# A change to a kernel

A Trainium2 kernel in Tile. Each change is traced through the code before it is run; then its result is given, and at the end why.

## The inputs

From the reference program:

~~~python
D_MODEL = 1024
BATCH = 1
SEQ = 512
DEPTH = 2
DEC_BATCH = 8
DEC_SEQ = 4
PAST_LEN = 4096
PAGE_SIZE = 128
N_MIXERS = 2
POOL_WINDOWS = (2, 4, 8, 16)
POOL_GROUPS = len(POOL_WINDOWS)
POOL_GROUP_DIM = D_MODEL // POOL_GROUPS
POOL_CTX = max(POOL_WINDOWS) - 1
N_HEADS = 8
HEAD_K = 128
HEAD_V = D_MODEL // N_HEADS
F_DIM = N_HEADS * HEAD_K
V_DIM = N_HEADS * HEAD_V
GLA_CHUNK = 64
D_FF = 2816
CONV_W = 3
N_POOL = (DEPTH + 1) // 2
N_HGRN = DEPTH // 2
EPS = 1e-6
kernel_name = "hybrid_pool_hgrn2_convffn_step"
_drawn_inputs = setup_inputs
def setup_inputs(seed: int = 0) -> dict:
    key = jax.random.key(seed)
    ks = jax.random.split(key, 24)
    f32 = jnp.float32
    nrm = lambda k, shape, s: jax.random.normal(k, shape, f32) * s
    return {
        "x_prompt": nrm(ks[0], (BATCH, SEQ, D_MODEL), 1.0),
        "x_sample": nrm(ks[1], (DEC_BATCH, DEC_SEQ, D_MODEL), 1.0),
        "state_pool": nrm(ks[2], (N_POOL, DEC_BATCH, POOL_CTX, D_MODEL), 1.0),
        "state_hgrn": nrm(ks[3], (N_HGRN, DEC_BATCH, N_HEADS, HEAD_K, HEAD_V), 0.5),
        "state_ffn_conv": nrm(ks[4], (DEPTH, DEC_BATCH, CONV_W - 1, 2 * D_FF), 1.0),
        "norm_mix_pre": 1.0 + nrm(ks[5], (DEPTH, D_MODEL), 0.05),
        "norm_mix_post": 1.0 + nrm(ks[6], (DEPTH, D_MODEL), 0.05),
        "norm_ffn_pre": 1.0 + nrm(ks[7], (DEPTH, D_MODEL), 0.05),
        "norm_ffn_post": 1.0 + nrm(ks[8], (DEPTH, D_MODEL), 0.05),
        "pool_w": nrm(ks[9], (N_POOL, POOL_GROUPS, POOL_GROUP_DIM, POOL_GROUP_DIM), POOL_GROUP_DIM ** -0.5),
        "pool_scale": 1.0 + nrm(ks[10], (N_POOL, D_MODEL), 0.1),
        "hgrn_w_in": nrm(ks[11], (N_HGRN, D_MODEL, 2 * F_DIM + 2 * V_DIM), D_MODEL ** -0.5),
        "hgrn_lb_logits": nrm(ks[12], (DEPTH, F_DIM), 0.5),
        "hgrn_gnorm": 1.0 + nrm(ks[13], (N_HGRN, HEAD_V), 0.05),
        "hgrn_w_out": nrm(ks[14], (N_HGRN, V_DIM, D_MODEL), V_DIM ** -0.5),
        "ffn_w_up": nrm(ks[15], (DEPTH, D_MODEL, 2 * D_FF), D_MODEL ** -0.5),
        "ffn_conv_w": nrm(ks[16], (DEPTH, CONV_W, 2 * D_FF), 0.5),
        "ffn_conv_b": nrm(ks[17], (DEPTH, 2 * D_FF), 0.02),
        "ffn_w_down": nrm(ks[18], (DEPTH, D_FF, D_MODEL), D_FF ** -0.5),
    }
def setup_inputs(seed=0):
    import zlib
    import numpy as np
    out = dict(_drawn_inputs(seed))
    spreads = {}
    factors = {}
    for name, (base, spread) in spreads.items():
        noise = np.random.default_rng([zlib.crc32(name.encode()), seed]).standard_normal(out[name].shape)
        drawn = base * np.exp(spread * noise) if base else spread * noise
        out[name] = __import__('jax').numpy.asarray(drawn.astype(out[name].dtype))
    for name, factor in factors.items():
        out[name] = (out[name] * factor).astype(out[name].dtype)
    return out
~~~

## The kernel

This version passes the check below. Parts that the changes do not touch are left out, as marked.

~~~python
from contextlib import ExitStack
import numpy as np
import concourse.bacc as _bacc
import concourse.bass as bass
import concourse.tile as _tile
from concourse import mybir as _mybir
from concourse._compat import with_exitstack
from concourse.bass_utils import run_bass_kernel_spmd
F32 = _mybir.dt.float32
F32R = _mybir.dt.float32r
I32 = _mybir.dt.int32
AF = _mybir.ActivationFunctionType
ALU = _mybir.AluOpType
P = 128
D = 1024
KT = 8
SEQ = 512
NB = 8
NL = 4
NS = NB * NL
TOK = SEQ + NS
HP = SEQ // 2
HS = NS // 2
HT = TOK // 2
HV = (slice(0, HP), slice(HP, TOK))
WIN = (2, 4, 8, 16)
CTX = 15
FF = 2816
NPAIR = FF // P
NH = 8
EPS = 1e-6
PARTS = (8, 7, 7)
LEVELS = (1, 2, 4, 8, 16, 32, 64)
BANDW = tuple(P + w - 1 for w in WIN)
BOFF = tuple(sum(BANDW[:i]) for i in range(4))
BTOT = sum(BANDW)
BFIX = sum(WIN)
UW = 2 + SEQ + NB * 6
GRP_D = 4
COLD = 7.0
PW = ((0, 0), (0, 1), (1, 0), (1, 1))
DW = (3, 9)
PACE = 0.3
MERGE = 4
BLKW = 16
CUTS = ((0, 1), (1, 2), (2, 3), (3, 4), (4, 6), (6, 8))
POOLK = (0, 1, 2, 3)
HK = (0, 0, 0, 3, 5, 7, 27, 39)
GRP_U = 6
RS_SEED, RS_S = 1595561600.0, 0.99995631
RS_A, RS_C = -3.180956322605204, 2.9610539841936094
RS_B, RS_D = -0.6773422020261817, 0.9603053427686068
O_MPRE, O_MPOST, O_FPRE, O_FPOST = 0, 16, 32, 48
O_PSC, O_LB, O_GN = 64, 72, 88
O_CW, O_CB = 89, 89 + 264
NPAR = O_CB + 88
C_ID, C_ONE, C_SB, C_MASK, C_BM = 0, 128, 256, 256 + 192, 256 + 192 + 448
NCST = C_BM + NB
class Plan:
    def __init__(self, tc):
        self.tc, self.ops, self.acc, self.tiles, self.tags = tc, [], {}, {}, {}
    def engine(self, name, eng):
        plan = self
        class Engine:
            def __getattr__(self, op):
                return lambda *a, **k: plan.record(name, getattr(eng, op), op, a, k)
        return Engine()
    @staticmethod
    def area(ap):
        if not hasattr(ap, "tensor"):
            ap = ap[tuple(slice(None) for _ in ap.shape)]
        t, (ps, pn), free = ap.tensor, ap.ap[0], sorted((st, n) for st, n in ap.ap[1:] if n > 1)
        runs, size = [ap.offset % ps], 1
        for st, n in free:
            if st <= size or len(runs) * n > 64:
                size += st * (n - 1)
            else:
                runs = [r + st * q for r in runs for q in range(n)]
        return t, ap.offset // ps, ap.offset // ps + pn, tuple((r, r + size) for r in sorted(runs))
    @staticmethod
    def meet(a, b):
        return a[0][0] < b[-1][1] and b[0][0] < a[-1][1] and any(x < v and u < y for x, y in a for u, v in b)
    @staticmethod
    def within(a, b):
        return all(any(u <= x and y <= v for u, v in b) for x, y in a)
    def hold(self, ap):
        t, p0, p1, runs = self.area(ap)
        w = max(h[0] for h in self.acc[t.name] if h[1] and self.meet(h[5], runs))
        self.held = set(self.ops[w][5])
    def after(self, ap):
        t, p0, p1, runs = self.area(ap)
        self.held = {max(h[0] for h in self.acc[t.name] if h[1] and h[3] < p1 and p0 < h[4] and self.meet(h[5], runs))}
    held = set()
    def record(self, eng, fn, name, args, kw):
# ... lines 95 to 98 left out
        self.held = set()
        for w, ap in [(False, a) for a in ins] + [(True, a) for a in outs]:
            if not hasattr(ap, "tensor") and not hasattr(ap, "tag"):
                continue
            if str(getattr(ap, "space", "")).endswith(bass.MemoryType.DRAM):
# ... lines 104 to 154 left out
    def emit(self):
# ... lines 156 to 162 left out
        for bufs, keys in self.tags.values():
# ... lines 164 to 216 left out
        for _ in range(n):
# ... lines 218 to 235 left out
            lo, e, cand = best
            i = max((c for c in cand if c[0] <= lo + 0.01), key=lambda c: (urgent[c[1]], tail[c[1]], -c[1]))[1]
            at = max(c[0] for c in cand if c[1] == i)
            ready[e].remove(i)
            o = ops[i]
            for k in o[6]:
                if k in opened:
                    continue
                opened.add(k)
                t = self.tiles[k][0]
                open_at[t].remove(min(open_at[t]))
# ... lines 247 to 252 left out
            else:
                end[i] = free[e]
            order.append((at, i))
            for j in succ[i]:
                miss[j] -= 1
                est[j] = max(est[j], end[i] + lat[e, ops[j][0]])
                if not miss[j]:
                    ready[ops[j][0]].append(j)
            for k in o[6]:
                left[k] -= 1
                if not left[k]:
                    last = max(end[x] for x in self.tiles[k][1])
                    open_at[self.tiles[k][0]].append(last + 0.1)
        nc = self.tc.nc
        with self.tc.manual_schedule(engines={e.engine for e in (nc.tensor, nc.vector, nc.scalar, nc.gpsimd, nc.sync)}):
# ... lines 268 to 273 left out
    def fillers(self, order, end):
# ... lines 275 to 279 left out
        stop = max(t for t, i in pe if i in mine)
        others = {i: t for t, i in order if i in mine and ops[i][0] != "PE"}
        lo = min((max(end[j] for j in ops[i][5]) for i in others), default=stop)
        hi = max((end[i] for i in others), default=stop) + 0.3
        out, last = [], min(t for t, i in pe if i in mine)
        for t, i in pe:
            at = last
            while at + 0.13 < min(t, stop):
                if at + 0.13 < lo or at > hi:
                    out.append((at, -1))
                at += 0.22 if at < COLD else 0.115
            last = max(last, end[i])
        last = max(end[i] for t, i in pe if i <= self.fill2)
        for t, i in pe:
            if i > self.fill2:
                while last + 0.13 < t:
                    out.append((last, -2))
                    last += 0.115
                last = end[i]
        return out
    filler = None
@with_exitstack
def trunk_step(ctx: ExitStack, tc: _tile.TileContext, xT, xp, xs, spool, s0, fctx, par, gb0, cst, bands,
               pw, wup, wdn, win, wout, yT, o_pp, o_ps, o_hp, o_hs, o_ff):
    nc = tc.nc
    plan = Plan(tc)
    PE, DVE, ACT, POOL, SP = (plan.engine(*e) for e in (
        ("PE", nc.tensor), ("DVE", nc.vector), ("ACT", nc.scalar), ("POOL", nc.gpsimd), ("SP", nc.sync)))
    one = ctx.enter_context(tc.tile_pool(name="one", bufs=1))
    big = ctx.enter_context(tc.tile_pool(name="big", bufs=1))
    tp = ctx.enter_context(tc.tile_pool(name="tp", bufs=24))
    wp = ctx.enter_context(tc.tile_pool(name="wp", bufs=3))
    rp = ctx.enter_context(tc.tile_pool(name="rp", bufs=2))
    sm = ctx.enter_context(tc.tile_pool(name="sm", bufs=4))
    psp = ctx.enter_context(tc.tile_pool(name="psp", bufs=2, space=bass.MemoryType.PSUM))
    pap = ctx.enter_context(tc.tile_pool(name="pap", bufs=4, space=bass.MemoryType.PSUM))
    def tt(shape=(P, TOK), dt=F32):
        return tp.tile(list(shape), dt, tag="t", name="t")
    def kslot(dt, shape=(P, TOK)):
        return tp.tile(list(shape), dt, tag="k", name="k", bufs=KT)
    def ps2():
        return psp.tile([P, 2, 512], F32, tag="ps", name="ps")
    def ps1():
        return pap.tile([P, 512], F32, tag="pa", name="pa")
    stream = []
    up_i, dn_i = {}, {}
    def add_ffn(li):
        p0 = 0
        for pi, n in enumerate(PARTS):
            for j in range(p0, p0 + n):
                up_i[li, j] = len(stream)
                stream.append((wup[li, j], KT))
                up_i[li, NPAIR + j] = len(stream)
                stream.append((wup[li, NPAIR + j], KT))
            for o in range(KT):
                dn_i[li, pi, o] = len(stream)
                stream.append((wdn[pi][li, o], n))
            p0 += n
    hin_i, hout_i = {}, {}
# ... lines 339 to 342 left out
    for h in range(NH):
        hgrn_order.append(("g", h))
    for kind, h in hgrn_order:
        hin_i[kind, h] = len(stream)
        stream.append((win["qfig".index(kind) * NH + h], KT))
    for o in range(KT):
        hout_i[o] = len(stream)
        stream.append((wout[o], KT))
    add_ffn(1)
    bases = (0, min(hin_i.values()), min(up_i[1, j] for j in range(2 * NPAIR)))
    def on_pool(i, c):
        return (i, c) in PW
    def by_dma(i):
        return any(DW[0] <= i - b < DW[1] for b in bases[1:])
# ... lines 357 to 359 left out
    def ensure(upto):
        while nxt[0] <= min(upto, len(stream) - 1):
            i = nxt[0]
            nxt[0] += 1
            src, kc = stream[i]
            if not by_dma(i):
                raw = tt((P, 512)) if kc * P <= 512 else wp.tile([P, KT * P], F32, tag="raw", name="raw")
                SP.dma_start(raw[:, 0:kc * P], src)
            chunks = []
            for c0 in range(0, kc, 4):
                n = min(4, kc - c0) * P
                if i in special:
                    sp, q = special[i]
                    wh, wl = sp[q + len(chunks)], sp[q + 2 + len(chunks)]
                else:
                    wh = wp.tile([P, 4 * P], F32R, tag="wh", name="wh", bufs=10)
                    wl = wp.tile([P, 4 * P], F32R, tag="wl", name="wl", bufs=10)
                if by_dma(i):
                    h, l, w = wh[:, 0:n], wl[:, 0:n], src[:, c0 * P:c0 * P + n]
                    POOL.dma_start(h, w)
                    ACT.activation(l, h.bitcast(F32), AF.Identity, scale=-1.0)
                    POOL.dma_start(l, w, accum_op=ALU.add)
                    chunks.append((wh, wl))
                    continue
                r = raw[:, c0 * P:c0 * P + n]
                ACT.activation(wh[:, 0:n], r, AF.Identity)
                (POOL if on_pool(i, c0 // 4) else DVE).tensor_tensor(wl[:, 0:n], r, wh[:, 0:n].bitcast(F32), op=ALU.subtract)
                chunks.append((wh, wl))
            prepared[i] = chunks
    def spare_slot(blocks, tags=None):
        if tags is None:
            sp = [kslot(F32R, (P, 4 * P)) for _ in range(8)]
        else:
            ts = [big.tile([P, 4, 4 * P], F32R, tag=tag, name="sp") for tag in tags]
            sp = [t[:, q, :] for t in ts for q in range(4)]
        for q, i in enumerate(blocks):
            special[i] = (sp, 4 * q)
    LOOK = 3
    def wsl(i, k):
        wh, wl = prepared[i][k // 4]
        s = slice((k % 4) * P, (k % 4 + 1) * P)
        return wh[:, s], wl[:, s]
    def mm3(o, i, k, rH, rL, sl, first, last):
        wh, wl = wsl(i, k)
        PE.matmul(o, wh, rH(k, sl), start=first, stop=False)
        PE.matmul(o, wh, rL(k, sl), start=False, stop=False)
        PE.matmul(o, wl, rH(k, sl), start=False, stop=last)
    def block(i, rH, rL, kc, cut=HT, tick=None):
        t = ps2()
        for k in range(kc):
            for hf, sl in enumerate((slice(0, cut), slice(cut, TOK))):
                mm3(t[:, hf, 0:sl.stop - sl.start], i, k, rH, rL, sl, k == 0, k == kc - 1)
                if tick:
                    tick()
        return t
    def group(idx, rH, rL, kc, each, hook=None, hold=(0, 0), pair=(0, 0), wide=(), hv=HV):
        for hf, sl in enumerate(hv):
            n = sl.stop - sl.start
            held = []
            os_ = {}
            step = 0
            runs = [range(pair[hf])] if pair[hf] else []
            runs += [[g] for g in range(pair[hf], len(idx))]
            for run in runs:
                for g in run:
                    if hf == 0 and g in wide:
                        if wide.index(g) % 2 == 0:
                            two = ps2()
                        os_[g] = two[:, wide.index(g) % 2, 0:n]
                    else:
                        os_[g] = ps1()[:, 0:n]
                for k in range(kc):
                    for g in run:
                        mm3(os_[g], idx[g], k, rH, rL, sl, k == 0, k == kc - 1)
                        for act in (hook or {}).get((hf, step), ()):
                            act()
                        step += 1
                for g in run:
                    held.append((g, os_[g]))
                if run[-1] >= hold[hf]:
                    for a in held:
                        each(a[0], a[1], hf)
                    held = []
    def whole(t, src):
        return t.rearrange("p (a c) -> p a c", a=2), src[:, :, 0:HT]
    prm = one.tile([P, NPAR], F32, name="prm")
    cs = one.tile([P, NCST], F32, name="cs")
    wz = one.tile([P, 64], F32, name="wz")
# ... lines 448 to 456 left out
    def load_tok(j):
        for q in range(2):
            SP.dma_start(htok[j][q], xp[j * P:(j + 1) * P, q * 512:(q + 1) * 512])
    def load_samples():
        def load(dst, src):
            plan.hold(seen[1])
            POOL.dma_start(dst, src)
        sp = spool.rearrange("(b c) d -> b c d", c=CTX)
        for q in range(2):
            load(hx[q][0:56, :], sp[:, 8:, q * 512:(q + 1) * 512])
        load(hy[1][0:64, :], sp[:, 0:8, 512:1024])
        for q in range(2):
            load(gb[q][64:128, :], gb0[:, q * 512:(q + 1) * 512])
    ACT.dma_start(prm[:, 0:O_CW], par[:, 0:O_CW])
    for q in range(2):
        POOL.dma_start(hx[q][64:64 + NS, :], xs[:, q * 512:(q + 1) * 512])
    load_tok(0)
    SP.dma_start(br, bands)
# ... lines 475 to 480 left out
    x = one.tile([P, KT, TOK], F32, name="x")
    ident = cs[:, C_ID:C_ID + P]
    ones = cs[:, C_ONE:C_ONE + P]
    def pcol(off):
        return prm[:, off:off + 1]
    def rstd_into(out, raw, scale, w, z, a, b):
        DVE.tensor_scalar(w, raw, scale * RS_S, EPS * RS_S, op0=ALU.mult, op1=ALU.add)
        DVE.tensor_scalar(z.bitcast(I32), w.bitcast(I32), -0.5, RS_SEED, op0=ALU.mult, op1=ALU.add)
        DVE.tensor_tensor(a, z, z, op=ALU.mult)
        DVE.tensor_tensor(a, a, w, op=ALU.mult)
        DVE.scalar_tensor_tensor(b, a, RS_A, a, op0=ALU.add, op1=ALU.mult)
        DVE.scalar_tensor_tensor(w, a, RS_B, a, op0=ALU.add, op1=ALU.mult)
        DVE.scalar_tensor_tensor(b, b, RS_C, z, op0=ALU.add, op1=ALU.mult)
        DVE.scalar_tensor_tensor(out, w, RS_D, b, op0=ALU.add, op1=ALU.mult)
    def col_rstd(acc, copies=1):
        n = acc.shape[1]
        pz = pap.tile([P, 512], F32, tag="pa", name="pr")
        parts = [(c, min(P, n - c * P)) for c in range(-(-n // P))]
        nc_ = len(parts)
        if n % P:
            plan.hold(acc)
            DVE.memset(pz[:, nc_ - 1:nc_], 1.0)
        for c, m in parts:
            PE.matmul(pz[0:m, c:c + 1], acc[:, c * P:c * P + m], ones[:, 0:1], start=True, stop=True)
        r, w, z, a, b = (sm.tile([P, nc_], F32, tag=f"c{q}", name="c") for q in range(5))
        rstd_into(r, pz[:, 0:nc_], 1.0 / (D * copies), w, z, a, b)
        dg = tt((P, n))
        for c, m in parts:
            DVE.tensor_scalar(dg[:, c * P:c * P + m], ident[:, 0:m], r[:, c:c + 1], None, op0=ALU.mult)
        return dg
    def colsums(pn, sqs, ks):
        for k in ks:
            j = k % 4 * 32
            plan.after(sqs[ks[-1]])
            PE.matmul(pn[j:j + 32], ones[:, 0:32], sqs[k], start=(k < 4), stop=(k >= 4), skip_group_check=True)
    def spread(dg, out):
        n = dg.shape[1]
        pb = pap.tile([P, 512], F32, tag="pa", name="pr")
        PE.matmul(pb[:, 0:n], ones, dg, start=True, stop=True)
        ACT.activation(out, pb[:, 0:n], AF.Identity)
    s2_ = [None]
    def tok_rstd(tiles):
        n = len(tiles)
        s1, s2, r, w, z, a, b = (sm.tile([P, 3], F32, tag=f"q{q}", name="q") for q in range(7))
        s2_[0] = s2
        junk, junk2 = tt((P, 512)), tt((P, 512))
        for j, t in enumerate(tiles):
            ACT.activation(junk, t[0], AF.Square, accum_out=s1[:, j:j + 1])
            DVE.scalar_tensor_tensor(junk2, t[1], 1.0, t[1], op0=ALU.mult, op1=ALU.mult, accum_out=s2[:, j:j + 1])
        DVE.tensor_tensor(s1[:, 0:n], s1[:, 0:n], s2[:, 0:n], op=ALU.add)
        rstd_into(*(t[:, 0:n] for t in (r, s1)), 1.0 / D, *(t[:, 0:n] for t in (w, z, a, b)))
        return r
    sb, rt, seen = {}, {}, {}
    def tok_tile(*js, more=()):
        r = tok_rstd([htok[j] for j in js] + [*more])
        for c, j in enumerate(js):
            seen[j] = s2_[0][:, c:c + 1]
            sb[j], rt[j] = tt((P, BTOT)), r[:, c:c + 1]
            DVE.tensor_scalar(sb[j], br[:, 0:BTOT], rt[j], None, op0=ALU.mult)
            for i, w in enumerate(WIN if j == 0 else ()):
                at = BTOT + sum(WIN[:i])
                DVE.tensor_scalar(sb[j][:, BOFF[i]:BOFF[i] + w], br[:, at:at + w], rt[j], None, op0=ALU.mult)
        return r[:, len(js):]
    def by_rstd(out, a, r, g):
        DVE.scalar_tensor_tensor(out, a, r, g, op0=ALU.mult, op1=ALU.mult)
    def tok_sample(r):
        for q in range(2):
            by_rstd(*(t[64:64 + NS] for t in (hx[q], hx[q], r, gb[q])))
    def pool_state():
        for q in range(2):
            lt = tt((P, 512))
            by_rstd(*(t[96:128] for t in (lt, htok[3][q], rt[3], gb[q])))
            POOL.dma_start(o_pp[:, q * 512:(q + 1) * 512], lt[113:128, :])
            plan.hold(R0[:, HV[0]])
            POOL.dma_start(o_ps[:, CTX - NL:CTX, q * 512:(q + 1) * 512], hx[q][64:64 + NS, :])
        plan.hold(R0[:, HV[0]])
        POOL.dma_start(o_ps[:, 0:CTX - NL, :], spool.rearrange("(b c) d -> b c d", c=CTX)[:, NL:CTX, :])
    xh = big.tile([P, KT, TOK], F32R, tag="P0", name="xh")
    def by_half(dt, name):
        ts = [big.tile([P, KT, sl.stop - sl.start], dt, tag=f"P1{hf}", name=name) for hf, sl in enumerate(HV)]
        def get(k, sl):
            hf = int(sl.start >= HP)
            return ts[hf][:, k, sl.start - HV[hf].start:sl.stop - HV[hf].start]
        return get
    pooled = by_half(F32, "pooled")
    xl = by_half(F32R, "xl")
    def getx(t):
        if callable(t):
            return t
        if isinstance(t, list):
            return lambda k, sl: t[k][:, sl]
        return lambda k, sl: t[:, k, sl]
    class Residual:
        def __init__(self, m, acc, gnext, oh=None, ol=None, rnext=None, hv=HV):
            self.a = (m, acc, gnext, oh, ol)
            self.rnext, self.hv = rnext, hv
            self.sums = {}
        def start_a(self, hf):
            acc = self.a[1]
            self.dg = col_rstd(acc[hf], 32) if isinstance(acc, dict) else col_rstd(acc[:, self.hv[hf]])
        def start_b(self, hf):
            m, acc, gnext, oh, ol = self.a
            sl = self.hv[hf]
            n = sl.stop - sl.start
            if gnext is None and not hf:
                rpost = tt((P, n))
                spread(self.dg, rpost)
            else:
                rpost = pap.tile([P, 512], F32, tag="pa", name="pr")[:, 0:n]
                PE.matmul(rpost, ones, self.dg, start=True, stop=True)
            if gnext is not None:
                pn = self.sums[hf] = pap.tile([P, 512], F32, tag="pa", name="pr")[:, 0:n]
            sqs = {}
            def low(k):
                DVE.scalar_tensor_tensor(getx(ol)(k, sl), x[:, k, sl], pcol(gnext + k), oh[:, k, sl].bitcast(F32),
                                         op0=ALU.mult, op1=ALU.subtract)
            for k0, k1 in (CUTS if gnext is None and hf else ((0, 1), (1, 2), (2, 4), (4, 6), (6, 8))):
                mk, xs_ = m[:, k0:k1, sl], x[:, k0:k1, sl]
                DVE.tensor_tensor(mk, mk, rpost.unsqueeze(1).broadcast_to([P, k1 - k0, n]), op=ALU.mult)
                if gnext is not None:
                    DVE.tensor_tensor(xs_, xs_, mk, op=ALU.add)
                for k in range(k0, k1):
                    xk = x[:, k, sl]
                    if gnext is None:
                        (POOL if hf == 0 or k in POOLK else DVE).tensor_tensor(xk, xk, m[:, k, sl], op=ALU.add)
                        SP.dma_start(yT[:, k, sl], xk)
                        continue
                    ACT.activation(oh[:, k, sl], xk, AF.Identity, scale=pcol(gnext + k))
                    sqs[k] = tt((P, n))
                    ACT.activation(sqs[k], xk, AF.Square)
                    if k:
                        low(k - 1)
                    if k % 4 == 3:
                        colsums(pn, sqs, range(k - 3, k + 1))
            if gnext is not None:
                low(KT - 1)
        def end_a(self, hf):
            pn = self.sums.pop(hf)
            an = tt((P, pn.shape[1]))
            ACT.activation(an, pn, AF.Identity)
            self.de = col_rstd(an, 32)
        def end_b(self, hf):
            spread(self.de, self.rnext[:, self.hv[hf]])
        def hooks(self):
            return {(0, 0): [lambda: self.start_a(1), lambda: self.end_a(0)], (0, 3): [lambda: self.end_b(0)],
                    (0, 7): [lambda: self.start_b(1)],
                    (0, 11): [lambda: self.end_a(1)], (0, 27): [lambda: self.end_b(1)]}
    R0 = rp.tile([P, TOK], F32, tag="R", name="R0")
    bs = ps1()
    def warm(eng):
        eng.matmul(bs[0:64, 256:320], wz, wz, start=True, stop=True)
    warm(PE)
    plan.filler, plan.fill_bank = lambda: warm(nc.tensor), plan.area(bs)[0]
    bankA = [ps2(), ps2()]
    def region(bank):
        return lambda f: bank[f // 4][:, (f // 2) % 2, (f % 2) * HP:(f % 2 + 1) * HP]
    def bmat(j, w, a, b):
        return sb[j][:, BOFF[w] + a:BOFF[w] + b]
    def lhs(j, f):
        return htok[j][f // 4][:, (f % 4) * P:(f % 4 + 1) * P]
    def band(j, reg):
        for f in range(KT):
            w = f // 2
            r = reg(f)
            n = BANDW[w]
            if j % 2 == 0:
                PE.matmul(r[:, 0:n], lhs(j, f), bmat(j, w, 0, n), start=(f % 2 == 0 and j == 0),
                          stop=False, skip_group_check=True)
            else:
                PE.matmul(r[:, P:2 * P], lhs(j, f), bmat(j, w, 0, P), start=False, stop=(f % 2 == 1),
                          skip_group_check=True)
    def spill():
        for f in range(KT):
            w = f // 2
            n = BANDW[w]
            PE.matmul(regB(f)[:, 0:n - P], lhs(1, f), bmat(1, w, P, n), start=(f % 2 == 0),
                      stop=False, skip_group_check=True)
    def samples():
        for f in range(KT):
# ... lines 660 to 662 left out
            if wide:
                plan.after(hy[f // 4][0:64, fs])
            PE.matmul(o, hx[f // 4][0:96, fs], cs[0:96, w:w + NS], start=True, stop=not wide, skip_group_check=True)
            if wide:
                PE.matmul(o, hy[f // 4][0:64, fs], cs[0:64, w + NS:w + 2 * NS], start=False, stop=True,
# ... lines 668 to 670 left out
    def evac_p(src, f, hf):
        out = pooled(f, slice(hf * HP, (hf + 1) * HP))
        if f % 2:
            DVE.tensor_scalar(out, src, pcol(O_MPRE + f), None, op0=ALU.mult)
        else:
            ACT.activation(out, src, AF.Identity, scale=pcol(O_MPRE + f))
    def project(hf):
        sl = HV[hf]
        n = sl.stop - sl.start
        pn = pap.tile([P, 512], F32, tag="pa", name="pr")[:, 0:n]
# ... lines 681 to 697 left out
    mp = big.tile([P, KT, TOK], F32, tag="P2", name="mp")
    accp = {}
    pg = sm.tile([P, KT], F32, tag="pg", name="pg", bufs=1)
# ... lines 701 to 710 left out
    for hf, c in ((0, 0), (0, 4), (1, 0), (1, 4)):
# ... lines 712 to 714 left out
    tok_sample(tok_tile(2, 3, more=[hx]))
# ... lines 716 to 730 left out
    def ffn(li, XH, XL, res, enter, mtile, leave, n_ahead, hv=HV):
        R = res.rnext
        cst_t = rp.tile([P, 2 * NPAIR * 18], F32, tag="fst", name="fst", bufs=1)
# ... lines 734 to 740 left out
        def cw(tap, j):
            return pcol(O_CW + (li * 3 + tap) * 44 + j)
        def new_u(j):
            u = tt((P, UW))
            us = u[:, 2 + SEQ:UW].rearrange("p (b c) -> p b c", c=6)
            if li == 0 and j % NPAIR < PARTS[0]:
                plan.hold(hx[1][64:64 + NS, :])
            POOL.memset(u[:, 0:2], 0.0)
            POOL.tensor_copy(us[:, :, 0:2], cv[:, j])
            return u, us
        def evac_half(u, us, o, hf):
            h = slice(hf * HP, (hf + 1) * HP)
            DVE.tensor_tensor(u[:, 2 + h.start:2 + h.stop], o[:, 0:HP], R[:, h], op=ALU.mult)
            if hf:
                DVE.tensor_tensor(us[:, :, 2:6], o[:, HP:].rearrange("p (b t) -> p b t", t=NL), Rs, op=ALU.mult)
        def evac_full(u, us, ps):
            DVE.tensor_tensor(u[:, 2:2 + SEQ].rearrange("p (a c) -> p a c", a=2), ps[:, :, 0:HP],
                              R[:, 0:SEQ].rearrange("p (a c) -> p a c", a=2), op=ALU.mult)
            DVE.tensor_tensor(us[:, :, 2:6], ps[:, 1, HP:HP + NS].rearrange("p (b t) -> p b t", t=NL), Rs, op=ALU.mult)
        def conv(u, us, j):
            POOL.tensor_copy(cv[:, j], us[:, :, 4:6])
            POOL.tensor_copy(pv[:, j], u[:, SEQ:SEQ + 2])
            c = tt((P, UW))
            n = UW - 2
            ACT.activation(c[:, 2:UW], u[:, 2:UW], AF.Identity, bias=pcol(O_CB + li * 44 + j), scale=cw(2, j))
            DVE.scalar_tensor_tensor(c[:, 2:UW], u[:, 1:UW - 1], cw(1, j), c[:, 2:UW], op0=ALU.mult, op1=ALU.add)
            DVE.scalar_tensor_tensor(c[:, 2:UW], u[:, 0:n], cw(0, j), c[:, 2:UW], op0=ALU.mult, op1=ALU.add)
            return c
        ys = {}
        gates = {}
        def finish(u, us, j):
# ... lines 772 to 777 left out
            g = gates.pop(j)
            y = tt()
            DVE.tensor_tensor(y[:, 0:SEQ], g[:, 2:2 + SEQ], c[:, 2:2 + SEQ], op=ALU.mult)
            def sv(t):
                return t[:, 2 + SEQ:UW].rearrange("p (b c) -> p b c", c=6)[:, :, 2:6]
            DVE.tensor_tensor(y[:, SEQ:TOK].rearrange("p (b t) -> p b t", t=NL), sv(g), sv(c), op=ALU.mult)
            yh = tt((P, TOK), F32R)
            yl = tt((P, TOK), F32R)
            ACT.activation(yh, y, AF.Identity)
            DVE.tensor_tensor(yl, y, yh.bitcast(F32), op=ALU.subtract)
            ys[j] = (yh, yl)
        acc = [None]
        def do_down(pi, o, src, sl):
            if o == 0 and pi == 2 and acc[0] is None:
                acc[0] = tt()
            if sl is None:
                (m, src), sl = whole(mtile[:, o, :], src), slice(0, TOK)
            else:
                m = mtile[:, o, sl]
            if pi == 0:
                ACT.activation(m, src, AF.Identity)
                return
            DVE.tensor_tensor(m, m, src, op=ALU.add)
            if pi < 2:
                return
            m, a = mtile[:, o, sl], acc[0][:, sl]
            if o == 0:
                ACT.activation(a, m, AF.Square)
            else:
                sq = tt()
                ACT.activation(sq[:, sl], m, AF.Square)
                (POOL if o < KT - GRP_D else DVE).tensor_tensor(a, a, sq[:, sl], op=ALU.add)
            ACT.activation(m, m, AF.Identity, scale=pcol(O_FPOST + li * 8 + o))
        p0 = 0
        for pi, n in enumerate(PARTS):
            if pi == 1 and li == 0:
                plan.after(m0[:, KT - 1, :])
                lower_bounds()
            j0 = p0
            blocks = []
            for j in range(p0, p0 + n):
                blocks += [j, NPAIR + j]
            if pi == 0:
                first, blocks = blocks[:GRP_U], blocks[GRP_U:]
                ensure(up_i[li, first[-1]])
                us_ = {}
                def each(g, o, hf):
                    if hf == 0:
                        us_[g] = new_u(first[g])
                    evac_half(*us_[g], o, hf)
                    if hf == 1:
                        finish(*us_[g], first[g])
                        ensure(up_i[li, first[g]] + GRP_U)
                group([up_i[li, j] for j in first], rH, rL, KT, each, enter(res), (4, 2),
                      (4, 2), (0, 1, 2, 3))
            for j in blocks:
# ... lines 834 to 838 left out
                finish(u, us, j)
            yH = lambda k, sl: ys[j0 + k][0][:, sl]
            yL = lambda k, sl: ys[j0 + k][1][:, sl]
            i0, i1 = dn_i[li, pi, 0], dn_i[li, pi, 1]
            ensure(i1 + LOOK - 1)
            t0, t1 = ps2(), ps2()
            for ks in (range(n - 1), range(n - 1, n)):
                for t, i in ((t0, i0), (t1, i1)):
# ... lines 847 to 850 left out
            do_down(pi, 1, t1, None)
            stop = KT if pi < 2 else KT - GRP_D
            for o in range(2, stop):
                i = dn_i[li, pi, o]
                ensure(i + LOOK)
                do_down(pi, o, block(i, yH, yL, n), None)
            if pi == 2:
                last = [dn_i[li, pi, o] for o in range(KT - GRP_D, KT)]
                ahead = last[-1] + n_ahead
                if n_ahead:
                    spare_slot([last[-1] + 1, last[-1] + 2])
                ensure(ahead)
                def each_d(g, o, hf):
                    do_down(2, KT - GRP_D + g, o, hv[hf])
                    if hf == 1:
                        ensure(ahead + 1 + g)
                nres = []
                def hk():
                    nres.append(leave(acc[0]))
                    nres[0].start_a(0)
                group(last, yH, yL, n, each_d, hv=hv, hook={(1, 0): [hk], (1, 3): [lambda: nres[0].start_b(0)]})
                SP.dma_start(o_ff[li], cst_t)
            p0 += n
        return nres[0]
    m0 = big.tile([P, KT, TOK], F32, tag="P2", name="m0")
    lbm = one.tile([P, 8, KT], F32, name="lbm")
    def lower_bounds():
        l0, l1 = prm[:, O_LB:O_LB + 8], prm[:, O_LB + 8:O_LB + 16]
        DVE.tensor_tensor(lbm[:, 0, :], l0, l1, op=ALU.max)
        DVE.tensor_tensor(lbm[:, 1, :], l0, lbm[:, 0, :], op=ALU.subtract)
        DVE.tensor_tensor(lbm[:, 2, :], l1, lbm[:, 0, :], op=ALU.subtract)
        ACT.activation(lbm[:, 1:3, :], lbm[:, 1:3, :], AF.Exp)
        DVE.tensor_tensor(lbm[:, 3, :], lbm[:, 1, :], lbm[:, 2, :], op=ALU.add)
        DVE.reciprocal(lbm[:, 4, :], lbm[:, 3, :])
        DVE.tensor_tensor(lbm[:, 1, :], lbm[:, 1, :], lbm[:, 4, :], op=ALU.mult)
        DVE.tensor_tensor(lbm[:, 2, :], lbm[:, 2, :], lbm[:, 4, :], op=ALU.mult)
        DVE.tensor_tensor(lbm[:, 3, :], lbm[:, 1, :], lbm[:, 2, :], op=ALU.add)
        DVE.tensor_tensor(lbm[:, 5, :], lbm[:, 3, :], lbm[:, 1, :], op=ALU.subtract)
        DVE.tensor_scalar(lbm[:, 6, :], lbm[:, 5, :], -1.0, 1.0, op0=ALU.mult, op1=ALU.add)
    def leave0(acc):
        return Residual(m0, acc, O_MPRE + 8, xh, xl, R1)
    R1 = rp.tile([P, TOK], F32, tag="R", name="R1")
    def enter0(res):
        acts = res.hooks()
        acts[1, 0] = [pool_state]
        return acts
    res0 = ffn(0, xh, xl, resp, enter0, m0, leave0, 2)
    idx = [hin_i[b] for b in hgrn_order[:GRP_U]]
    ensure(idx[-1])
    oh = big.tile([P, KT, TOK], F32R, tag="P2", name="oh")
    ol = [None] * NH
    hd = {}
    qm = one.tile([P, NB * 36], F32, name="qm")
    DVE.memset(qm, 0.0)
    q2 = rp.tile([P, 2 * NPAIR * 18], F32, tag="fst", name="q2", bufs=1)[:, 0:768]
    def proj(ps):
        u = tt()
        DVE.tensor_tensor(u[:, 0:SEQ].rearrange("p (a c) -> p a c", a=2), ps[:, :, 0:HP],
                          R1[:, 0:SEQ].rearrange("p (a c) -> p a c", a=2), op=ALU.mult)
        DVE.tensor_tensor(u[:, SEQ:TOK], ps[:, 1, HP:HP + NS], R1[:, SEQ:TOK], op=ALU.mult)
        return u
    def do_f(fx, h):
        F = tt()
        K = tt()
        ACT.activation(F, fx, AF.Sigmoid)
        ACT.activation(K, fx, AF.Sigmoid, scale=-1.0)
        DVE.tensor_scalar(F, F, lbm[:, 6, h:h + 1], lbm[:, 5, h:h + 1], op0=ALU.mult, op1=ALU.add)
        DVE.tensor_scalar(K, K, lbm[:, 6, h:h + 1], None, op0=ALU.mult)
        hd[h] = {"F": F, "K": K}
    def do_q(qx, h):
        q = tt()
        ACT.activation(q, qx, AF.Sigmoid)
        DVE.scalar_tensor_tensor(q, qx, float(P) ** -0.5, q, op0=ALU.mult, op1=ALU.mult)
        hd[h]["q"] = q
    def do_i(v, h):
        hd[h]["v"] = v
    def chunk(t, c):
        return t[:, c * P:(c + 1) * P]
    def samp(t):
        return t[:, SEQ:TOK]
    def attention(h):
# ... lines 932 to 934 left out
        def load():
            st["s0"] = [tt((P, 4, P)) for _ in range(2)]
            for s in range(2):
                POOL.dma_start(st["s0"][s], s0[:, h, 4 * s:4 * s + 4, :])
        def stacked(out, t):
            t3 = sm.tile([P, 3, NS], F32, tag="t3", name="t3", bufs=2)
            ACT.activation(t3, samp(t).unsqueeze(1).broadcast_to([P, 3, NS]), AF.Identity)
            PE.transpose(out[0:96, 0:P], t3.rearrange("p a c -> p (a c)"), ident)
        def transposes():
            pt, pt2 = ps1(), ps1()
            for c in range(4):
                PE.transpose(pt[:, c * P:(c + 1) * P], chunk(v, c), ident)
            stacked(pt2, v)
            V = tt((P, 4, P))
            ACT.activation(V, pt.rearrange("p (c e) -> p c e", c=4), AF.Identity)
            VV = tt((P, 2, P))
# ... lines 951 to 955 left out
        def diag():
# ... lines 957 to 962 left out
            A = tt((P, 4, P))
            As = sm.tile([P, NS], F32, tag="As", name="As", bufs=2)
# ... lines 965 to 981 left out
        def oddv(t, w):
            return t.rearrange("p (n r w) -> p n r w", r=2, w=w)
# ... lines 984 to 995 left out
                def half(t, v):
                    return t.rearrange("p c (n r v) -> p c n r v", r=2, v=v)[:, :, :, 1, :]
# ... lines 998 to 1078 left out
        def states():
            pu = ps1()
            for c in range(4):
                PE.matmul(pu[:, c * P:(c + 1) * P], st["Kt"][:, c, :], st["V"][:, c, :], start=True, stop=True)
            S = tt((P, 4, P))
            ACT.activation(S[:, 0, :], pu[:, 0:P], AF.Identity)
            for c in range(1, 4):
                DVE.scalar_tensor_tensor(S[:, c, :], S[:, c - 1, :], st["F"][:, c:c + 1], pu[:, c * P:(c + 1) * P],
                                         op0=ALU.mult, op1=ALU.add)
            POOL.dma_start(o_hp[:, h, :], S[:, 3, :])
            st["S"] = S
        def output():
# ... lines 1091 to 1104 left out
            ss, r, w, z, a, b = (sm.tile([P, 5], F32, tag=f"o{q}", name="o", bufs=2) for q in range(6))
# ... lines 1106 to 1114 left out
        def sstates():
            for s in range(2):
# ... lines 1117 to 1122 left out
                for j in range(4):
                    DVE.scalar_tensor_tensor(st["s0"][s][:, j, :], st["s0"][s][:, j, :],
                                             st["F4"][:, SEQ // 4 + 4 * s + j:SEQ // 4 + 4 * s + j + 1], pb[:, j * P:(j + 1) * P],
                                             op0=ALU.mult, op1=ALU.add)
                POOL.dma_start(o_hs[:, h, 4 * s:4 * s + 4, :], st["s0"][s])
        def back():
            pq, pq2 = ps1(), ps1()
            for c in range(4):
                PE.transpose(pq[:, c * P:(c + 1) * P], st["on"][:, c, :], ident)
            PE.transpose(pq2[:, 0:NS], st["ons"][0:NS], ident[0:NS, 0:NS])
            o = kslot(F32)
            ACT.activation(o[:, 0:SEQ], pq, AF.Identity)
            ACT.activation(o[:, SEQ:TOK], pq2[:, 0:NS], AF.Identity)
            hd[h]["on"] = o
        return [load, transposes, diag] + [lambda li=li: level(li) for li in range(len(LEVELS))] + \
            [ktrans, states, output, sstates, back]
    def do_g(gx, h):
        sg = tt()
        ACT.activation(sg, gx, AF.Sigmoid)
        DVE.scalar_tensor_tensor(sg, gx, pcol(O_GN), sg, op0=ALU.mult, op1=ALU.mult)
        DVE.tensor_tensor(sg, hd[h]["on"], sg, op=ALU.mult)
        ACT.activation(oh[:, h], sg, AF.Identity)
        ol[h] = kslot(F32R)
        DVE.tensor_tensor(ol[h], sg, oh[:, h].bitcast(F32), op=ALU.subtract)
    DO = {"f": do_f, "q": do_q, "i": do_i, "g": do_g}
    rH, rL = getx(xh), getx(xl)
    pending = []
    pace = [0.0, 0.0]
    def tick():
        pace[0] += pace[1]
        while pace[0] >= 1.0:
            pace[0] -= 1.0
            if pending:
                pending.pop(0)()
    ut = {}
    def each_p(g, o, hf):
        if hf == 0:
            ut[g] = tt()
        DVE.tensor_tensor(ut[g][:, HV[hf]], o, R1[:, HV[hf]], op=ALU.mult)
        if hf == 1:
            kind, h = hgrn_order[g]
            DO[kind](ut[g], h)
            if kind == "i":
                pending.extend(attention(h))
            ensure(idx[g] + GRP_U)
    group(idx, rH, rL, KT, each_p, res0.hooks(), (4, 2), (4, 2), (0, 1, 2, 3))
    for kind, h in hgrn_order[GRP_U:]:
        i = hin_i[kind, h]
        ensure(i + LOOK)
        while kind == "g" and "on" not in hd[h]:
            pending.pop(0)()
        pace[1] = PACE
        t = block(i, rH, rL, KT, HP, tick)
        DO[kind](proj(t), h)
        if kind == "i":
            pending += attention(h)
    while pending:
        pending.pop(0)()
    rH, rL = getx(oh), getx(ol)
    mo = big.tile([P, KT, TOK], F32, tag="P0", name="mo")
    acc1 = tt()
    tiles = {}
    def do_out(o, src, sl):
        if sl is None:
            m, src = whole(mo[:, o, :], src)
            a, sl = whole(acc1, src)[0], slice(0, TOK)
        else:
            m, a = mo[:, o, sl], acc1[:, sl]
        ACT.activation(m, src, AF.Identity, scale=pcol(O_MPOST + 8 + o))
        if o == 0:
            ACT.activation(a, src, AF.Square)
        else:
            sq = tt()
            ACT.activation(sq[:, sl] if len(src.shape) == 2 else whole(sq, src)[0], src, AF.Square)
            a = acc1[:, sl]
            (POOL if o < KT - GRP_D else DVE).tensor_tensor(a, a, sq[:, sl], op=ALU.add)
    ensure(hout_i[1] + LOOK - 1)
    t0, t1 = ps2(), ps2()
    for ks in (range(KT - 1), range(KT - 1, KT)):
        for o, t in ((0, t0), (1, t1)):
            for k in ks:
                for hf in range(2):
                    mm3(t[:, hf, 0:HT], hout_i[o], k, rH, rL, slice(hf * HT, (hf + 1) * HT), k == 0, k == KT - 1)
    do_out(0, t0, None)
    do_out(1, t1, None)
    for o in range(2, KT - GRP_D):
        ensure(hout_i[o] + LOOK)
        do_out(o, block(hout_i[o], rH, rL, KT), None)
    last = [hout_i[o] for o in range(KT - GRP_D, KT)]
    spare_slot([up_i[1, 0], up_i[1, NPAIR]], ("P10", "P11"))
    ensure(last[-1] + 2)
    def each_o(g, o, hf):
        do_out(KT - GRP_D + g, o, HV[hf])
        if hf == 1:
            ensure(last[-1] + 3 + g)
    R2 = rp.tile([P, TOK], F32, tag="R", name="R2")
    res1 = Residual(mo, acc1, O_FPRE + 8, oh, ol, R2)
    group(last, rH, rL, KT, each_o, {(1, 0): [lambda: res1.start_a(0)], (1, 3): [lambda: res1.start_b(0)]})
    HVE = (slice(0, HP + NS), slice(HP + NS, TOK))
    m1 = big.tile([P, KT, TOK], F32, tag="P0", name="m1")
    res2 = ffn(1, oh, ol, res1, Residual.hooks, m1, lambda acc: Residual(m1, acc, None, hv=HVE), 0, HVE)
    fz = ps1()
    PE.matmul(fz[0:64, 0:64], wz, wz, start=True, stop=True)
    plan.filler2, plan.fill2 = lambda: nc.tensor.matmul(fz[0:64, 0:64], wz, wz, start=True, stop=True), len(plan.ops) - 1
    res2.start_a(1)
    res2.start_b(1)
    plan.emit()
def _constants():
    cst = np.zeros((P, NCST), np.float32)
    cst[:, C_ID:C_ID + P] = np.eye(P)
    cst[:, C_ONE:C_ONE + P] = 1.0
    s = np.arange(P)[:, None]
    for li, w in enumerate(LEVELS):
        blk = np.arange(64)[None, :] // w
        cst[:, C_MASK + li * 64:C_MASK + (li + 1) * 64] = (s // w == 2 * blk)
    blk = np.arange(64)[None, :] // (2 * MERGE)
    for slot, r in ((LEVELS.index(MERGE) + 1, 1), (5, 0)):
        cst[:, C_MASK + slot * 64:C_MASK + (slot + 1) * 64] = (s // MERGE == 4 * blk + r)
    cst[:, C_BM:C_BM + NB] = (np.arange(P)[:, None] % NS // NL == np.arange(NB)[None, :])
    for wi, w in enumerate(WIN):
        for b in range(NB):
            for t in range(NL):
# ... lines 1245 to 1255 left out
    for f in range(2):
        for wi, w in enumerate(WIN):
            t = np.arange(BANDW[wi])[None, :]
            cnt = np.minimum(t + 1, w) if f == 0 else w
# ... lines 1260 to 1263 left out
def _cols(a):
    a = np.asarray(a)
    return np.ascontiguousarray(a.reshape(-1, P).T)
def kernel(**inputs):
# ... lines 1268 to 1276 left out
    def blocks(w, kc):
        k, m = w.shape[-2:]
        lead = w.shape[:-2]
        r = w.reshape(*lead, k // P, P, m // P, P)
        n = len(lead)
        r = r.transpose(*range(n), n + 2, n + 1, n, n + 3)
        return np.ascontiguousarray(r.reshape(*lead, m // P, P, kc * P))
# ... lines 1284 to 1302 left out
    ap = {k: nc.dram_tensor(k, v.shape, _mybir.dt.from_np(v.dtype), kind="ExternalInput").ap()
          for k, v in arrays.items()}
    op = {k: nc.dram_tensor(k, s, F32, kind="ExternalOutput").ap() for k, s in outs.items()}
# ... lines 1306 to 1324 left out
~~~

## The check

Each version is built for the chip and then run in the instruction-level simulator with its race detector on. The run must end, and the outputs must be finite and agree with the reference within bounds. A version can fail by a data race, a semaphore race, a deadlock, NaN or inf, wrong values, a read of memory that it has not written, or a refusal by the build. The simulator fills memory that was never written with NaN and refuses most reads of bytes that still belong to an earlier tile. Tile gives a tile its slot at its first write; tiles of one tag take their slots in the order in which the code first writes them, while other ready work may be reordered; a deadlock over slots is found when the kernel is built.

## Change 1, to the kernel above

~~~diff
--- before.py
+++ after.py
@@ -44,7 +44,8 @@
 MERGE = 4
 BLKW = 16
 CUTS = ((0, 1), (1, 2), (2, 3), (3, 4), (4, 6), (6, 8))
-POOLK = (0, 1, 2, 3)
+POOLK = ((0, 1, 2, 3), (0, 2, 4))
+PEK = (1, 3, 5, 6)
 HK = (0, 0, 0, 3, 5, 7, 27, 39)
 GRP_U = 6
 RS_SEED, RS_S = 1595561600.0, 0.99995631
@@ -294,7 +295,7 @@
             if i > self.fill2:
                 while last + 0.13 < t:
                     out.append((last, -2))
-                    last += 0.115
+                    last += 0.3
                 last = end[i]
         return out
     filler = None
@@ -492,7 +493,7 @@
         DVE.scalar_tensor_tensor(w, a, RS_B, a, op0=ALU.add, op1=ALU.mult)
         DVE.scalar_tensor_tensor(b, b, RS_C, z, op0=ALU.add, op1=ALU.mult)
         DVE.scalar_tensor_tensor(out, w, RS_D, b, op0=ALU.add, op1=ALU.mult)
-    def col_rstd(acc, copies=1):
+    def col_rstd(acc, copies=1, more=()):
         n = acc.shape[1]
         pz = pap.tile([P, 512], F32, tag="pa", name="pr")
         parts = [(c, min(P, n - c * P)) for c in range(-(-n // P))]
@@ -500,8 +501,11 @@
         if n % P:
             plan.hold(acc)
             DVE.memset(pz[:, nc_ - 1:nc_], 1.0)
-        for c, m in parts:
-            PE.matmul(pz[0:m, c:c + 1], acc[:, c * P:c * P + m], ones[:, 0:1], start=True, stop=True)
+        terms = [acc, *more]
+        for t in terms:
+            for c, m in parts:
+                PE.matmul(pz[0:m, c:c + 1], t[:, c * P:c * P + m], ones[:, 0:1], start=(t is acc and c == 0),
+                          stop=(t is terms[-1] and c == nc_ - 1), skip_group_check=True)
         r, w, z, a, b = (sm.tile([P, nc_], F32, tag=f"c{q}", name="c") for q in range(5))
         rstd_into(r, pz[:, 0:nc_], 1.0 / (D * copies), w, z, a, b)
         dg = tt((P, n))
@@ -571,13 +575,14 @@
             return lambda k, sl: t[k][:, sl]
         return lambda k, sl: t[:, k, sl]
     class Residual:
-        def __init__(self, m, acc, gnext, oh=None, ol=None, rnext=None, hv=HV):
+        def __init__(self, m, acc, gnext, oh=None, ol=None, rnext=None, hv=HV, last=None):
             self.a = (m, acc, gnext, oh, ol)
             self.rnext, self.hv = rnext, hv
             self.sums = {}
+            self.last = last
         def start_a(self, hf):
             acc = self.a[1]
-            self.dg = col_rstd(acc[hf], 32) if isinstance(acc, dict) else col_rstd(acc[:, self.hv[hf]])
+            self.dg = col_rstd(acc[hf], 32) if isinstance(acc, dict) else col_rstd(acc[:, self.hv[hf]], more=[self.last[hf]])
         def start_b(self, hf):
             m, acc, gnext, oh, ol = self.a
             sl = self.hv[hf]
@@ -594,6 +599,13 @@
             def low(k):
                 DVE.scalar_tensor_tensor(getx(ol)(k, sl), x[:, k, sl], pcol(gnext + k), oh[:, k, sl].bitcast(F32),
                                          op0=ALU.mult, op1=ALU.subtract)
+            pes = {}
+            if gnext is None and hf:
+                for i, k in enumerate(PEK):
+                    if i % 2 == 0:
+                        two = ps2()
+                    px = pes[k] = two[:, i % 2, 0:n]
+                    PE.matmul(px, ident, x[:, k, sl], start=True, stop=False)
             for k0, k1 in (CUTS if gnext is None and hf else ((0, 1), (1, 2), (2, 4), (4, 6), (6, 8))):
                 mk, xs_ = m[:, k0:k1, sl], x[:, k0:k1, sl]
                 DVE.tensor_tensor(mk, mk, rpost.unsqueeze(1).broadcast_to([P, k1 - k0, n]), op=ALU.mult)
@@ -602,7 +614,11 @@
                 for k in range(k0, k1):
                     xk = x[:, k, sl]
                     if gnext is None:
-                        (POOL if hf == 0 or k in POOLK else DVE).tensor_tensor(xk, xk, m[:, k, sl], op=ALU.add)
+                        if k in pes:
+                            PE.matmul(pes[k], ident, m[:, k, sl], start=False, stop=True)
+                            ACT.activation(xk, pes[k], AF.Identity)
+                        else:
+                            (POOL if k in POOLK[hf] else DVE).tensor_tensor(xk, xk, m[:, k, sl], op=ALU.add)
                         SP.dma_start(yT[:, k, sl], xk)
                         continue
                     ACT.activation(oh[:, k, sl], xk, AF.Identity, scale=pcol(gnext + k))
@@ -787,6 +803,7 @@
             DVE.tensor_tensor(yl, y, yh.bitcast(F32), op=ALU.subtract)
             ys[j] = (yh, yl)
         acc = [None]
+        lasts = {}
         def do_down(pi, o, src, sl):
             if o == 0 and pi == 2 and acc[0] is None:
                 acc[0] = tt()
@@ -806,7 +823,10 @@
             else:
                 sq = tt()
                 ACT.activation(sq[:, sl], m, AF.Square)
-                (POOL if o < KT - GRP_D else DVE).tensor_tensor(a, a, sq[:, sl], op=ALU.add)
+                if o == KT - 1:
+                    lasts[int(sl.start > 0)] = sq[:, sl]
+                else:
+                    (POOL if o < KT - GRP_D else DVE).tensor_tensor(a, a, sq[:, sl], op=ALU.add)
             ACT.activation(m, m, AF.Identity, scale=pcol(O_FPOST + li * 8 + o))
         p0 = 0
         for pi, n in enumerate(PARTS):
@@ -866,7 +886,7 @@
                         ensure(ahead + 1 + g)
                 nres = []
                 def hk():
-                    nres.append(leave(acc[0]))
+                    nres.append(leave(acc[0], lasts))
                     nres[0].start_a(0)
                 group(last, yH, yL, n, each_d, hv=hv, hook={(1, 0): [hk], (1, 3): [lambda: nres[0].start_b(0)]})
                 SP.dma_start(o_ff[li], cst_t)
@@ -887,8 +907,8 @@
         DVE.tensor_tensor(lbm[:, 3, :], lbm[:, 1, :], lbm[:, 2, :], op=ALU.add)
         DVE.tensor_tensor(lbm[:, 5, :], lbm[:, 3, :], lbm[:, 1, :], op=ALU.subtract)
         DVE.tensor_scalar(lbm[:, 6, :], lbm[:, 5, :], -1.0, 1.0, op0=ALU.mult, op1=ALU.add)
-    def leave0(acc):
-        return Residual(m0, acc, O_MPRE + 8, xh, xl, R1)
+    def leave0(acc, last):
+        return Residual(m0, acc, O_MPRE + 8, xh, xl, R1, last=last)
     R1 = rp.tile([P, TOK], F32, tag="R", name="R1")
     def enter0(res):
         acts = res.hooks()
@@ -1181,6 +1201,7 @@
     rH, rL = getx(oh), getx(ol)
     mo = big.tile([P, KT, TOK], F32, tag="P0", name="mo")
     acc1 = tt()
+    last1 = {}
     tiles = {}
     def do_out(o, src, sl):
         if sl is None:
@@ -1195,6 +1216,9 @@
             sq = tt()
             ACT.activation(sq[:, sl] if len(src.shape) == 2 else whole(sq, src)[0], src, AF.Square)
             a = acc1[:, sl]
+            if o == KT - 1:
+                last1[int(sl.start > 0)] = sq[:, sl]
+                return
             (POOL if o < KT - GRP_D else DVE).tensor_tensor(a, a, sq[:, sl], op=ALU.add)
     ensure(hout_i[1] + LOOK - 1)
     t0, t1 = ps2(), ps2()
@@ -1216,11 +1240,11 @@
         if hf == 1:
             ensure(last[-1] + 3 + g)
     R2 = rp.tile([P, TOK], F32, tag="R", name="R2")
-    res1 = Residual(mo, acc1, O_FPRE + 8, oh, ol, R2)
+    res1 = Residual(mo, acc1, O_FPRE + 8, oh, ol, R2, last=last1)
     group(last, rH, rL, KT, each_o, {(1, 0): [lambda: res1.start_a(0)], (1, 3): [lambda: res1.start_b(0)]})
     HVE = (slice(0, HP + NS), slice(HP + NS, TOK))
     m1 = big.tile([P, KT, TOK], F32, tag="P0", name="m1")
-    res2 = ffn(1, oh, ol, res1, Residual.hooks, m1, lambda acc: Residual(m1, acc, None, hv=HVE), 0, HVE)
+    res2 = ffn(1, oh, ol, res1, Residual.hooks, m1, lambda acc, last: Residual(m1, acc, None, hv=HVE, last=last), 0, HVE)
     fz = ps1()
     PE.matmul(fz[0:64, 0:64], wz, wz, start=True, stop=True)
     plan.filler2, plan.fill2 = lambda: nc.tensor.matmul(fz[0:64, 0:64], wz, wz, start=True, stop=True), len(plan.ops) - 1
~~~

### Trace

1. The hunks in order.
- `POOLK` becomes a pair indexed by `hf`; `PEK = (1, 3, 5, 6)` is new.
- `fillers`: the spacing of the `-2` fillers goes from 0.115 to 0.3; these are matmuls into `fz` (tag "pa").
- `col_rstd`: new `more`; the matmuls into `pz` (tag "pa", one bank) loop over terms, with `start` on the first only.
- `Residual`: `last` is stored; `start_a` passes `more=[self.last[hf]]` when `acc` is not a dict.
- `start_b`: for `gnext is None and hf`, two `ps2()` tiles (tag "ps", bufs 2) receive `ident` times `x`, then `m`; ACT copies back to `xk`.
- `do_down` and `do_out`: for `o == 7` the add into `a` is dropped, and `sq[:, sl]` (tag "t", bufs 24) is kept in `lasts` or `last1`.
- `leave`, `leave0`, `res1`, `res2` pass these dicts on.

2. `col_rstd` flags, one term. `end_a` calls `col_rstd(an, 32)` with n = 256 or 288. For n = 288: `parts` = (0,128), (1,128), (2,32) and `nc_` = 3. Matmul c=0 has `start=True` and writes 128 partitions. The Trainium skill, PSUM — Partial Sum Buffer, states that such a matmul clears the written-bits of the whole 2 KiB bank on the quadrants it writes, and that a later matmul without the flag overwrites where the bit is clear and adds where it is set. It also states that matmuls land in issue order. So c=1 and c=2 find clear bits and overwrite. The page's condition for one start per bank is disjoint columns; the columns are 0, 1, 2.

3. Is the seed `DVE.memset(pz[:, nc_ - 1:nc_], 1.0)` now added to, since c=2 lost `start=True`? The memset does not touch the bits. c=0 clears column 2 on all four quadrants. c=2 then overwrites partitions 0..31, while 32..127 keep 1.0. This needs c=0 to execute before c=2. Both read `acc`, but they write different columns of `pz`. Whether `Plan` keeps their recorded order is decided in `record` and `emit`, which are partly left out. If c=1 or c=2 ran before c=0, it would add onto stale bits, and c=0 would then clear its bits so that the second term overwrote it. One printed line bears on this: the pick key `(urgent, tail, -c[1])` prefers the lower index on ties. The printed lines do not close it fully.

4. Two terms, in recorded order. For n = 256: acc c0 (start), acc c1 (overwrite), last c0 (add), last c1 (add, stop). For n = 288 there are six matmuls. The term `last` c2 adds on partitions 0..31, m = 32, exactly one quadrant, whose bits acc c2 set. Each column then holds the sum over partitions of squares for o = 0..6 plus o = 7, which is the earlier total, and the scale `1.0 / (D * copies)` still fits. In `dg`, `ident[:, 0:32] * r[:, 2:3]` reads rows 32..127 of `r`, which come from the seed 1.0 and are finite.

5. Shapes of `last`. With `HV`, `sl` is 0:256 (key 0) and 256:544 (key 1, width 288). With `HVE` it is 0:288 (key 0) and 288:544 (key 1, width 256). `acc[:, self.hv[hf]]` has the same width, because `each_d` passes `hv[hf]` and `each_o` passes `HV[hf]`, and the residuals use `HV`, `HV` and `HVE`. Where `sq` is kept (part 2 and `do_out`), `o == 7` arrives through `group` (o = 4..7), so `sl` is a true half. `ACT.activation(sq[:, sl], ...)` writes exactly the bytes read later.

6. Is the key present at the time of use? In `group`, `step` restarts per `hf`, and `hold=(0, 0)` makes `each` run after every block. All of hf=0, including g=3 (o=7), has finished before hook `(1, 0)` calls `start_a(0)`, so `lasts[0]` exists. `start_a(1)` is called from `hooks()` `(0, 0)` of the next group, or from `res2.start_a(1)`, after `lasts[1]` was filled; the dict is shared by reference. For `resp`, `self.last` is None. Its construction is in left-out lines, and the printed `accp = {}` points to the dict branch, which never reads `last`.

7. Slot pressure on tag "t". Before, each `sq` lived until its add into `a`. Now the o=7 tile lives until the `col_rstd` matmuls, which directly followed that add through `acc`. Its readers need only a "pa" slot for `pz`, which the same matmuls needed before. The count of `tt()` calls is unchanged, and a new wait cycle from one of 24 slots held slightly longer is unlikely.

8. The PE residual, `res2.start_b(1)`, n = 256. i=0: tile A, k=1 in `two[:, 0, 0:256]`; i=1: k=3 in `two[:, 1]`; i=2: tile B, k=5; i=3: k=6. A tile is `[P, 2, 512]` fp32, 4 KiB, so each `px` has a bank of its own. Can one `start=True` clear another open group? No, since the four groups sit in four banks. Both "ps" slots are needed at once, and bufs is 2. Their previous owners are the down blocks o=2,3 of part 2, released by `do_down`'s DVE add, which does not depend on `res2`. PSUM stays at 2×2 + 4 = 8 banks. `fz` and `rpost` hold two of four "pa" slots, and `pz` is released after `rstd_into`.

9. Values and order there. `ident.T @ x` plus `ident.T @ m` gives x + m, with `m` read after the DVE multiply by `rpost` (CUTS: k=1 in (1,2), 3 in (3,4), 5 in (4,6), 6 in (6,8)). Both operands are F32 in SBUF, `ident` from `cs` and `m1` declared F32, and the output is PSUM with N = 256 ≤ 512. ACT reads bank 0 of A for k=1 while PE may write bank 1 for k=3, which are different banks. ACT's write of `xk` depends on the second matmul, which follows the first matmul's read of `x`. `SP.dma_start(yT...)` reads `xk` after that write; Tile generates these waits. Can PE stall on `m`? The first four matmuls need only `x`, and `rpost`'s matmul is recorded before them.

10. Coverage of k. hf=1: PE takes 1, 3, 5, 6; POOL takes 0, 2, 4; DVE takes 7. hf=0: POOL takes 0..3 and DVE 4..7, all SBUF operands starting at partition 0. Every k is added once and stored once.

11. Filler spacing. Fewer matmuls go into `fz[0:64, 0:64]`, a bank that nothing else uses, so the values are unaffected.

12. Weighing. No certain fault appears on the printed lines. The riskiest new access is the start-less matmul into `pz` columns 1 and 2. It is closed by `start=(t is acc and c == 0)` on a 128-partition output, provided the order of step 3 holds; otherwise wrong values would result. A smaller risk is an objection to the shared groups, which `skip_group_check=True` addresses. The forecast is a pass.

Verdict before the run: it passes the check (chance of passing: 77 in 100).

### Result

The version passed the check.

## Why change 1 passed

A near version deadlocked:

~~~text
DeadlockException: Deadlock detected!
Tile pr_2180 (needed by I-14874, InstMatmult from kernel.py::274) is waiting for a slot of tag 'pa' of pool 'pap' (bufs=4); all of that tag's slots are held by pa_2172, pa_2181, pa_2182, pa_2183.
If the tiles on a line above must be live at the same time, raise bufs= for their tag or give some of them another tag.
  line 1328, in kernel: with _tile.TileContext(nc) as tc:
~~~

From that version to this one:

~~~diff
--- before.py
+++ after.py
@@ -602,6 +602,8 @@
             pes = {}
             if gnext is None and hf:
-                for k in PEK:
-                    px = pes[k] = ps1()[:, 0:n] if k % 2 else ps2()[:, 0, 0:n]
+                for i, k in enumerate(PEK):
+                    if i % 2 == 0:
+                        two = ps2()
+                    px = pes[k] = two[:, i % 2, 0:n]
                     PE.matmul(px, ident, x[:, k, sl], start=True, stop=False)
             for k0, k1 in (CUTS if gnext is None and hf else ((0, 1), (1, 2), (2, 4), (4, 6), (6, 8))):
~~~

The easiest place to break is slot use in the last `start_b(1)`. Each `px` is opened early by `PE.matmul(px, ident, x[:, k, sl], start=True, stop=False)`. It is released only after `m` is scaled by `rpost`, added, and copied out by ACT.

The near version took `ps1()` for odd k. With `PEK = (1, 3, 5, 6)` that is three "pa" tiles, likely pa_2181 to pa_2183. By allocation count pa_2172 is likely `fz`, which the fillers keep writing, and pr_2180 is likely `rpost`: `pz`, five small tiles and `dg` lie between them. All four slots were held and `rpost` waited for one. The three `px` waited for `rpost`, and `fz` likely for later fillers on PE.

The rule comes from the message: tiles of one tag that must be live together cannot outnumber `bufs`. Here five met `bufs=4`. That build gives no program.

The line that keeps it right is `if i % 2 == 0: two = ps2()`. Four `px` fill two "ps" tiles, against `bufs=2`, with one bank each. This step then adds nothing to "pa" beyond `fz`, `pz` and `rpost`. The earlier "ps" owners are freed by `do_down` without `res2`. Separate banks also keep the four `start=True` flags apart, as the Trainium skill, PSUM — Partial Sum Buffer, requires. A chip run: not run.

The trace in hindsight. Step 8 decided it: two "ps" tiles against bufs 2, four banks, and `fz` and `rpost` in two of four "pa" slots. 

Step 9 leaned on "recorded before them". The near version's message, read by the allocation count above, shows the `px` tiles holding slots ahead of `rpost`, so recorded order is no protection; the separate tag is.

Step 3 rested on the left-out `record` and `emit`. Step 6 guessed the dict branch for `resp`. The pass settles that `resp` never indexes a missing `last`, that the shared groups are accepted, and that the emitted `pz` order gives right values in the simulator. Step 12 ranked the `pz` flags first; the near version failed on slots.

To carry over. When a change opens PSUM accumulators early and their closing matmul depends on another PSUM tile, count every tile of each tag that must be live together against `bufs`. Include tiles held by filler matmuls, and do not assume the recorded order survives a reordering scheduler such as `Plan`.
